# A change to a kernel

A Trainium2 kernel in raw Bass. Each change is traced through the code before it is run; then its result is given, and at the end why.

## The inputs

From the reference program:

~~~python
D_MODEL = 1024
BATCH = 1
SEQ = 512
DEPTH = 2
D_FF = 2816
D_MIX = D_MODEL
HEAD_DIM = 64
N_HEADS = 8
N_KV_HEADS = 2
GROUP = N_HEADS // N_KV_HEADS
ATTN_W = N_HEADS * HEAD_DIM
KV_W = N_KV_HEADS * HEAD_DIM
CONV_CH = D_MIX - ATTN_W
CONV_WIDTH = 31
WINDOW = 128
BLOCK = 128
ROT_DIM = HEAD_DIM // 4
ROPE_THETA = 500000.0
PLE_DIM = 256
EPS = 1e-6
IN_W = ATTN_W + 2 * KV_W + 2 * CONV_CH
SPLITS = (ATTN_W, ATTN_W + KV_W, ATTN_W + 2 * KV_W, ATTN_W + 2 * KV_W + CONV_CH)
N_GDN = 6
N_NSA = 6
N_NSA_KV = 2
NSA_REP = N_NSA // N_NSA_KV
N_SB = 4
D_GDN = N_GDN * HEAD_DIM
D_NSA = N_NSA * HEAD_DIM
D_NSA_KV = N_NSA_KV * HEAD_DIM
D_SB = N_SB * HEAD_DIM
D_MIX_2 = D_GDN + D_NSA + D_SB
GDN_CONV = 4
GDN_CHUNK = 64
CMP_LEN = 32
CMP_STRIDE = 16
CMP_HIDDEN = 128
SEL_BLOCK = 64
SEL_TOPK = 16
WINDOW_2 = 512
Q_BLOCK = 128
FFN_CONV = 3
D_PLE = 256
ROPE_THETA_2 = 10000.0
NEG = -1e30
FORCE_SCORE = 1e4
SPLIT_POINTS = tuple(int(c) for c in np.cumsum(SPLIT_SIZES)[:-1])
def setup_inputs(seed=0):
    out = dict(first_inputs(seed))
    for name, value in second_inputs(seed + 1).items():
        if name != "x":
            out[name + "_2"] = value
    return out
def setup_inputs(seed=0):
    import zlib
    import numpy as np
    out = dict(_drawn_inputs(seed))
    spreads = {}
    factors = {'ffn1_norm': 4.172,
     'attn_out_norm': 2.839,
     'conv_out_norm': 3.582,
     'ffn2_norm': 6.932,
     'ple_norm': 5.36,
     'ln_mix_2': 4.817,
     'gdn_norm_2': 24.156,
     'nsa_pe_k_2': 8.0,
     'nsa_norm_2': 64.0,
     'sb_norm_2': 64.0,
     'ln_ffn_2': 7.29,
     'ln_ple_2': 64.0,
     'ple_norm_2': 180.542,
     'ln_final_2': 167.247,
     'nsa_pe_v_2': 7.651}
    for name, (base, spread) in spreads.items():
        noise = np.random.default_rng([zlib.crc32(name.encode()), seed]).standard_normal(out[name].shape)
        drawn = base * np.exp(spread * noise) if base else spread * noise
        out[name] = jnp.asarray(drawn.astype(out[name].dtype))
    for name, factor in factors.items():
        out[name] = (out[name] * factor).astype(out[name].dtype)
    return out
~~~

## The kernel

This version passes the check below. Parts that the changes do not touch are left out, as marked.

~~~python
import itertools
from contextlib import ExitStack, contextmanager
import numpy as np
import concourse.bass as bass
from concourse import mybir
F32 = mybir.dt.float32
F32R = mybir.dt.float32r
I32 = mybir.dt.int32
ACT = mybir.ActivationFunctionType
ALU = mybir.AluOpType
AX_X = mybir.AxisListType.X
P = 128
T = 512
# ... lines 14 to 25 left out
FFN_UNITS = sum(2 * g + DC for g in GROUPS)
# ... lines 27 to 65 left out
class Layout:
    def __init__(self, nc, start, size):
        self.nc, self.at, self.end = nc, start, start + size
    def __call__(self, name, shape, dt=F32):
        size = 4 * int(np.prod(shape[1:]))
        t = self.nc.alloc_sbuf_tensor_at(name, shape, dt, offset=self.at)
        self.at += (size + 31) // 32 * 32
        assert self.at <= self.end, (name, self.at, self.end)
        return t
CONST = {}
CON_A = 2 * P + 1
def const_columns():
    q = np.arange(P)
    parts = {}
    parts["ident"] = np.eye(P)
    parts["eps"] = np.full((P, 1), EPS)
    parts["mean_d"] = np.full((P, P), 1.0 / D)
    parts["eps2"] = np.full((P, 1), EPS * EPS)
    parts["mean_eps"] = np.full((P, P), EPS / D)
    parts["mean_c"] = np.full((P, P), 1.0 / 512)
    causal = np.where(q[None, :] <= q[:, None], 0.0, NEG)
    parts["band"] = np.concatenate([np.where(q[None, :] > q[:, None], 0.0, NEG), causal], 1)
    r = q % HD
    partner = np.where(r < 8, q + 8, np.where(r < 16, q - 8, q))
    parts["swap1"] = (q[:, None] == partner[None, :]) * 1.0
    f = np.float32(500000.0) ** (-np.arange(0, 16, 2, dtype=np.float32) / np.float32(16))
    parts["freq1"] = np.where(r < 16, f[r % 8], 0.0)[:, None]
    parts["sign1"] = np.where(r < 8, -1.0, np.where(r < 16, 1.0, 0.0))[:, None]
    r2 = q % HD
    parts["swap2"] = (q[:, None] == np.where(r2 < 32, q + 32, q - 32)[None, :]) * 1.0
    f2 = np.float32(10000.0) ** (-np.arange(32, dtype=np.float32) / np.float32(32))
    parts["freq2"] = f2[r2 % 32][:, None]
    parts["sign2"] = np.where(r2 < 32, -1.0, 1.0)[:, None]
    parts["head_sum"] = (q[:, None] // HD == q[None, :] // HD) * 1.0
    parts["causal"] = np.concatenate([np.zeros((P, 3 * P)), causal], 1)
    parts["seen"] = np.where(q[:, None] <= q[None, :], 0.0, NEG)
# ... lines 102 to 107 stand in the diff
        s = 2 ** n
        parts[f"level{n}"] = ((q[:, None] // (2 * s) == q[None, :] // (2 * s)) & (q[:, None] // s % 2 == 0)
                              & (q[None, :] // s % 2 == 1)) * 1.0
    tok = q[:, None] + P * np.arange(NB)[None, :]
    parts["cmp_mask"] = np.where(16 * np.arange(32)[None, None, :] + 31 <= tok[:, :, None], 0.0, NEG).reshape(P, -1)
    parts["cmp_any"] = (tok >= 31) * 1.0
    at, cols = {}, 0
    for k, v in parts.items():
        at[k] = (cols, v.shape[1])
        cols += v.shape[1]
    return at, np.concatenate(list(parts.values()), 1).astype(np.float32)
# ... lines 119 to 127 left out
for _k, _w in [("mix", 8), ("ffn", 8), ("gate", 8), ("ple", 8), ("conv", 36), ("fconv", 132), ("a_log", 1), ("dt", 1),
# ... lines 129 to 133 left out
def build(nc, io, which):
    with ExitStack() as ctx:
# ... lines 136 to 138 left out
        sb = Layout(nc, base, room - 256)
        at, table = const_columns()
        NCONST = table.shape[1]
        h = sb("h", [P, DC, T])
        x_at = sb.at
        xh = sb("xh", [P, DC, T], F32R)
        xl = sb("xl", [P, DC, T], F32R)
        f_at = sb.at
        fh = sb("fh", [P, 8, T], F32R)
        fl = sb("fl", [P, 8, T], F32R)
# ... lines 149 to 154 stand in the diff
        rstd = sb("rstd", [P, T])
        gbuf_at = sb.at
        gbuf = sb("gbuf", [P, T])
        ubuf = sb("ubuf", [P, T])
        sbuf = sb("sbuf", [P, T])
        fbuf = sb("fbuf", [P, T])
        sq = sb("sq", [P, 2, T])
        e_at = sb.at
        e_t = sb("e_t", [P, DC, T])
        gfin = sb("gfin", [P, 24])
        mix_at = sb.at
        small1 = Layout(nc, mix_at, sb.end - mix_at)("small1", [P, NS1])
        small2 = Layout(nc, mix_at, sb.end - mix_at)("small2", [P, NS2])
        acc1 = Layout(nc, f_at, 4096)("acc1", [P, T])
        acc2 = Layout(nc, f_at + 2048, 2048)("acc2", [P, T])
        def c(name):
            a, n = at[name]
            return con[:, a:a + n]
        ps = [ctx.enter_context(nc.psum_tensor(f"ps{k}", [P, 512], F32)) for k in range(8)]
        DB, STAT, BK = ps[0:2], ps[2], ps[3:8]
# ... lines 175 to 180 left out
        def start_block(first, sems):
            with ExitStack() as own:
                s = {n: own.enter_context(nc.semaphore(n)) for n in ["start_in", "start_dve", "start_act"]}
                ids = [v.num for v in s.values()]
                tb = Layout(nc, f_at, 32768)
# ... lines 186 to 189 left out
                with nc.Block() as block:
                    @block.sync
                    def _(sp):
                        n = 2
                        sp.dma_start(posi[:, :], io["pos" + k]).then_inc(s["start_in"], 16)
                        sp.dma_start(con[:, :], io["consts"]).then_inc(s["start_in"], 16)
# ... lines 196 to 253 left out
        def final_norm(gain, out):
            with ExitStack() as own:
                s = {n: own.enter_context(nc.semaphore(n)) for n in ["gain_in", "fin_sq", "fin_sum", "fin_dve", "fin_out"]}
                ids = [v.num for v in s.values()]
                gcol = Layout(nc, f_at, 32768)("gcol" + gain, [P, DC])
# ... lines 259 to 297 left out
        COMMON = ["x_hi", "x_lo",
                  "sq_done", "sq_add", "sq_sum", "stat_read", "act_step", "dve_step", "silu", "ff", "ff_hi", "ff_lo",
# ... lines 300 to 315 left out
        def act_split(act, s, st, i, k):
# ... lines 317 to 319 left out
            nc.scalar.activation(wh[k % 2][:, :], raw[k % 4][:, :], ACT.Copy).then_inc(s["w_hi"], 1)
        def dve_split(dve, s, st, i, k):
            dve.wait_ge(s["w_hi"], i * 4 + (k + 1))
            nc.vector.tensor_tensor(wl[k % 2][:, :], raw[k % 4][:, :], wh[k % 2][:, :].bitcast(F32),
                                    ALU.subtract).then_inc(s["w_lo"], 1)
# ... lines 325 to 355 left out
        def act_tile(act, s, st, j, gain, n, dst=xh):
            scale = 1.0 if isinstance(gain, str) else gain[:, j:j + 1]
            nc.scalar.activation(dst[:, j, :], h[:, j, :], ACT.Copy, scale=scale).then_inc(s["x_hi"], 1)
# ... lines 359 to 383 left out
        def dve_tile(dve, s, st, j, gain, n, hi=xh, lo=xl):
            dve.wait_ge(s["x_hi"], n + 1)
            scale = 1.0 if isinstance(gain, str) else gain[:, j:j + 1]
            nc.vector.scalar_tensor_tensor(lo[:, j, :], h[:, j, :], scale,
                                           hi[:, j, :].bitcast(F32), ALU.mult, ALU.subtract).then_inc(s["x_lo"], 1)
# ... lines 389 to 514 left out
        def act_swiglu(act, s, st, i, k, chunk, n, g8, size):
# ... lines 516 to 520 left out
            nc.scalar.activation(fh[:, chunk, :], fbuf[:, :], ACT.Copy).then_inc(s["ff_hi"], 1)
# ... lines 522 to 524 left out
            v.tensor_tensor(gbuf[:, :], DB[k % 2][:, :], rstd[:, :], ALU.mult).then_inc(s["bank"], 1)
            dve_split(dve, s, st, i, k + 2)
            dve.wait_ge(s["unit"], i * 4 + (k + 2))
            v.tensor_tensor(ubuf[:, :], DB[(k + 1) % 2][:, :], rstd[:, :], ALU.mult).then_inc(s["bank"], 1)
# ... lines 529 to 535 left out
        def block1():
# ... lines 537 to 543 left out
            with ExitStack() as own:
# ... lines 545 to 593 left out
                for layer in range(DEPTH):
# ... lines 595 to 598 left out
                    with nc.Block() as block:
                        @block.sync
                        def _(sp):
                            if first:
                                sp.dma_start(raw[0][:, :], stream(0)[0]).then_inc(s["raw0"], 16)
                                for q in range(4):
                                    sp.dma_start(h[:, 2 * q:2 * q + 2, :], io["x"][:, 2 * q:2 * q + 2])\
                                        .then_inc(s[f"h_in{q}"], 16)
                                    if q == 0:
                                        sp.dma_start(con[:, 0:CON_A], io["consts"][:, 0:CON_A]).then_inc(s["con_a"], 16)
                                for u in range(1, 4):
                                    sp.dma_start(raw[u][:, :], stream(0)[u]).then_inc(s[f"raw{u}"], 16)
                                sp.dma_start(con[:, CON_A:], io["consts"][:, CON_A:]).then_inc(s["con_in"], 16)
# ... lines 612 to 652 left out
                        def _(pe):
                            st = Count()
                            mm = nc.tensor.matmul
# ... lines 656 to 717 left out
                            def values(m):
                                b = m // 4
                                keys = 1 if b == 0 else 2
                                pe.wait_ge(s["pt_ready"], m + 1)
                                if m % 4 == 0 and b >= 2:
                                    pe.wait_ge(s["o_ready"], b - 1)
                                for e in range(2):
                                    hd = m % 4 * 2 + e
                                    for kb in range(keys):
                                        last = mm((BK[3], DB[0])[b % 2][:, hd * HD:(hd + 1) * HD],
                                                  pt[:, m % 2, e, kb * P:(kb + 1) * P],
                                                  v_tok[:, b - keys + 1 + kb, hd // 4 * HD:hd // 4 * HD + HD],
                                                  start=(kb == 0), stop=(kb == keys - 1))
                                last.then_inc(s["pv_mm"], 1)
# ... lines 732 to 780 left out
                            mm(STAT[:, :], c("mean_d"), e_sum, start=True, stop=True).then_inc(s["e_mm"], 1)
# ... lines 782 to 816 left out
                        def _(act):
                            st = Count(w_hi=o + (not first))
                            A = nc.scalar.activation
                            if first:
                                act.dma_start(small[:, :], io["small1"][layer]).then_inc(s["small_in"], 16)
# ... lines 822 to 831 left out
                            act.dma_start(p_t[:, :, :], io["p1"][layer]).then_inc(s["p_in"], 16)
                            done = built = 0
                            for n in range(14):
                                if n < 13:
                                    act_split(act, s, st, 0, o + U1_IN + n + 2)
                                if n < 8 and n % 2 == 0:
                                    act.wait_ge(s["bank"], o + U1_IN + n + 1)
                                    A(sbuf[:, :], v_t[:, :], ACT.Sigmoid).then_inc(s["gate"], 1)
# ... lines 840 to 846 left out
                            A(p_hi[:, :, :], p_t[:, :, :], ACT.Copy).then_inc(s["p_hi"], 1)
# ... lines 848 to 903 left out
                            for q in range(CT):
                                act.wait_ge(s["conv_normed"], q + 1)
                                A(fh[:, 4 + q, :], y[:, q, :], ACT.Copy).then_inc(s["conv_hi"], 1)
# ... lines 907 to 944 left out
                            for n in range(DC):
# ... lines 946 to 948 left out
                                A(sbuf[:, :], DB[n % 2][:, :], ACT.Sigmoid).then_inc(s["sig"], 1)
# ... lines 950 to 960 left out
                        def _(dve):
# ... lines 962 to 976 left out
                                v.tensor_tensor(fbuf[:, :], buf[:, :], cos[:, :], ALU.mult).then_inc(s["dve_step"], 1)
# ... lines 978 to 999 left out
                            for n in range(14):
# ... lines 1001 to 1017 left out
                                if n < 8 and n % 2 == 1:
                                    dve.wait_ge(s["gate"], n // 2 + 1)
# ... lines 1020 to 1064 left out
                            def finish(b):
                                cols = slice(b * H1, (b + 1) * H1)
# ... lines 1067 to 1081 left out
                            def attn_lo(b):
                                dve.wait_ge(s["attn_hi"], b + 1)
                                cols = slice(b * P, (b + 1) * P)
                                v.tensor_tensor(fl[:, 0:4, cols],
                                                TAIL[b][:, :].rearrange("p (c t) -> p c t", c=4),
                                                fh[:, 0:4, cols].bitcast(F32), ALU.subtract).then_inc(s["attn_lo"], 1)
                            scale(0)
                            for m in range(PAIRS):
# ... lines 1090 to 1097 left out
                                if m == 1:
                                    dve.wait_ge(s["p_hi"], 1)
                                    v.tensor_tensor(p_lo[:, :, :], p_t[:, :, :], p_hi[:, :, :].bitcast(F32),
                                                    ALU.subtract).then_inc(s["p_lo"], 1)
# ... lines 1102 to 1113 left out
                                if m == 7:
                                    dve.wait_ge(s["mean_mm"], 1)
                                    for q in range(CT):
                                        v.tensor_tensor(y[:, q, :], y[:, q, :], STAT[:, :], ALU.subtract)\
# ... lines 1118 to 1138 left out
                            for q in range(CT):
                                dve.wait_ge(s["conv_hi"], q + 1)
                                v.tensor_tensor(fl[:, 4 + q, :], y[:, q, :], fh[:, 4 + q, :].bitcast(F32),
                                                ALU.subtract).then_inc(s["conv_lo"], 1)
# ... lines 1143 to 1178 left out
                                v.tensor_tensor(gbuf[:, :], sbuf[:, :], e_t[:, n, :], ALU.mult).then_inc(s["bank"], 1)
# ... lines 1180 to 1188 left out
                    nc.gpsimd.sem_clear(range(min(ids), max(ids) + 1))
                    nc.all_engine_barrier()
        def block2():
# ... lines 1192 to 1198 stand in the diff
                              "z_mm", "z_abs", "z_ln", "z_sp", "e_mm", "e_exp", "sbo_mm", "sb_done",
                              "w1_in", "dup_in", "dup_ready",
                              "hid_zero", "hid_mm", "hid", "cmp_mm", "cmp_kv", "cs_mm", "cs_sub",
# ... lines 1202 to 1205 left out
            with ExitStack() as own:
                s = {n: own.enter_context(nc.semaphore(n)) for n in names}
                ids = [v.num for v in s.values()]
                s.update(flow)
                m = Layout(nc, mix_at, sb.end - mix_at)
                small = small2
                m.at += -(-4 * NS2 // 32) * 32
                gl_ = Layout(nc, m.at, 32768)
                gh, gl = (gl_(f"gate2{n}", [P, DC, T], F32R) for n in ("hi", "lo"))
                small_end = m.at
# ... lines 1216 to 1218 left out
                tok_at = m.at
                tok = m("tok", [P, 4, NB, P])
                rows_t = m("rows_t", [P, T])
                rows_k = m("rows_k", [P, NB, P])
                o_all = Layout(nc, e_at, 16384)("o_all", [P, NB, D])
                cbuf = m("cbuf", [P, 2, T + 3])
                ybuf = m("ybuf", [P, T])
                f = Layout(nc, f_at, 32768)
# ... lines 1227 to 1232 stand in the diff
                    return small[:, o:o + n]
                gtaps = g("conv").rearrange("p (c j) -> p c j", c=9)
                ftaps = g("fconv").rearrange("p (c j) -> p c j", j=3)
# ... lines 1236 to 1241 left out
                def act_conv_pair(act, s, st, i, k, chunk, n, g8, size):
                    w = chunk * 2 + 2 * g8
                    def first_tap(half):
                        act.wait_ge(s["bank"], i * 4 + (k + half + 1))
                        nc.scalar.activation((ybuf, ubuf)[half][:, :], cbuf[:, half, 3:], ACT.Copy,
# ... lines 1247 to 1261 left out
                    nc.scalar.activation(fh[:, chunk, :], fbuf[:, :], ACT.Copy).then_inc(s["ff_hi"], 1)
                def dve_conv_pair(dve, s, st, i, k, chunk, n, g8, size):
                    v = nc.vector
                    w = chunk * 2 + 2 * g8
                    def remainder(chunk, n):
                        dve.wait_ge(s["ff_hi"], n + 1)
                        v.tensor_tensor(fl[:, chunk, :], fbuf[:, :], fh[:, chunk, :].bitcast(F32), ALU.subtract)\
# ... lines 1269 to 1297 left out
                a = Layout(nc, x_at, 32768)
                hd2 = lambda layout_, name: [layout_(f"{name}{n}", [P, NB, P]) for n in range(2)]
                a_at = a.at
# ... lines 1301 to 1303 left out
                p_l = Layout(nc, a_at, 8192)
                p_hi = p_l("p_hi2", [P, 2, T], F32R)
                p_lo = p_l("p_lo2", [P, 2, T], F32R)
                tri_t = [hd2(a, "tri_t"), hd2(Layout(nc, tok_at, 4096), "tri_u")]
                b2_ = Layout(nc, gbuf_at, 12288)
# ... lines 1309 to 1314 left out
                eg, egl, bet, beg = (tiny[:, n * 24:(n + 1) * 24].rearrange("p (b h) -> p b h", b=NB) for n in range(4))
                last = tiny[:, 96:108].rearrange("p (t b) -> p t b", t=3)
                hsum = tiny[:, 200:264].rearrange("p (b h) -> p b h", b=NB)
                gate_w = tiny[:, 128:200].rearrange("p (b c) -> p b c", b=NB)
                g6 = rows_t[0:6, :]
                ALL = slice(0, P)
                def by_head(ap):
                    return ap.rearrange("p b (h d) -> p b h d", d=HD)
                def col_bc(ap, shape):
                    return ap.unsqueeze(len(shape) - 1).to_broadcast(shape)
                def col_bc_mid(ap):
                    return ap.unsqueeze(2).to_broadcast([P, 2, HN, 32])
                soft, ones = cbuf[0:6, 0, 3:], cbuf[0:6, 1, 3:]
                def pe_rows(pe, s):
                    mm, tr = nc.tensor.matmul, nc.tensor.transpose
                    pe.wait_ge(s["g_rows"], 1)
                    for b in range(NB):
                        tr(BK[2][:, b * P:(b + 1) * P], rows_t[:, b * P:(b + 1) * P], c("ident"))
                    for t in range(GT):
                        ins = mm(BK[3][:, 4 * t:4 * t + 4], c("pick2")[0:6, t * P:(t + 1) * P], g6[:, P - 1::P],
                                 start=True, stop=True)
                    ins.then_inc(s["rows_mm"], 1)
# ... lines 1337 to 1345 stand in the diff
                    st.up("act_step")
# ... lines 1347 to 1352 stand in the diff
                    A(eg, rows_k[:, :, 0:6], ACT.Exp).then_inc(s["act_step"], 1)
                    st.up("act_step")
                    A(egl, rows_k[:, :, 96:102], ACT.Exp).then_inc(s["tok_exp"], 1)
                    A(last, BK[3][:, 0:12].rearrange("p (t b) -> p t b", t=3), ACT.Exp).then_inc(s["last_exp"], 1)
                def dve_soft(dve, s, st):
                    v = nc.vector
                    dve.wait_ge(s["bank"], o + 1)
                    v.tensor_scalar(soft, rows_t[0:6, :], g("dt")[0:6, :], None, ALU.add)\
# ... lines 1361 to 1364 left out
                def dve_rows(dve, s, st):
# ... lines 1366 to 1375 left out
                    for b in range(NB):
                        v.tensor_tensor_scan(g6[:, blk_of(b)], ones[:, blk_of(b)], soft[:, blk_of(b)],
# ... lines 1378 to 1380 left out
                    gb = g6.rearrange("p (b t) -> p b t", b=NB)
                    v.tensor_tensor(rows_t[96:102, :].rearrange("p (b t) -> p b t", b=NB),
                                    gb[:, :, P - 1:P].to_broadcast([6, NB, P]), gb, ALU.subtract)\
                        .then_inc(s["g_rows"], 1)
                def dve_row_toks(dve, s, st):
                    v = nc.vector
                    dve.wait_ge(s["rows_mm"], 1)
# ... lines 1388 to 1400 stand in the diff
                SQUARES = {1: 3, 2: 4, 4: 5, 8: 6, 10: 0, 15: 7, 16: 1}
                SQ_ORDER = (3, 4, 5, 6, 0, 7, 1, 2)
                cl = Layout(nc, f_at + 18432, 14336)
# ... lines 1404 to 1408 left out
                def blk_of(b):
                    return slice(b * P, (b + 1) * P)
# ... lines 1411 to 1418 left out
                def pre_reader(t, i):
                    if i < READS:
                        return "pre_read", READS * t + i + 1
# ... lines 1422 to 1427 stand in the diff
                    back = 4 if t == 0 else 1
                    if (t, i) == (1, 0):
                        pe.wait_ge(s["pre_read"], READS)
                    if i >= back or t:
# ... lines 1432 to 1441 stand in the diff
                        for b in range(NB):
                            ins = mm(bank[:, blk_of(b)], qkv[r, 3 + t, blk_of(b)],
                                     kb_t[r, blk_of(b)] if i % 2 else qkv[r, t, blk_of(b)], start=True, stop=True)
                    elif i < 9:
# ... lines 1446 to 1452 stand in the diff
                        for b in range(NB):
                            ins = tr(bank[:, blk_of(b)], tri_t[t % 2][hd][:, b, :], c("ident"))
                    ins.then_inc(s["pre_mm"], 1)
                def dve_pre(dve, s, st, t, i):
                    v = nc.vector
                    sh = [P, NB, 2, HD]
                    h2 = slice(2 * t, 2 * t + 2)
# ... lines 1460 to 1464 left out
                    elif i < 3:
                        for b in range(NB):
                            ins = v.scalar_tensor_tensor(dec[i - 1][:, b, :], bank[:, blk_of(b)],
                                                         rows_k[:, b, 2 * t + i - 1:2 * t + i], c("seen"),
                                                         ALU.subtract, ALU.add)
# ... lines 1470 to 1482 left out
                    elif i == 8:
                        v.tensor_tensor(heads4(qkv[:, 6 + t, :]), heads4(bank), col_bc(bet[:, :, h2], sh), ALU.mult)\
                            .then_inc(s["pre_read"], 1)
                def dve_tri0(dve, s, st, t):
                    for hd in range(2):
                        dve.wait_ge(s["low0"], 2 * t + hd + 1)
                        nc.vector.tensor_tensor(tri_t[t % 2][hd][:, :, :],
                                                c("ident").unsqueeze(1).to_broadcast([P, NB, P]), dec[hd][:, :, :],
                                                ALU.subtract).then_inc(s["tri0"], 1)
# ... lines 1492 to 1500 left out
                def act_tri0(act, s, st, t):
                    for hd in range(2):
                        act.wait_ge(s["pre_mm"], PIECES * t + 11 + hd)
                        nc.scalar.activation(tri[hd][:, :, :], view(pre_bank(t, 10 + hd)), ACT.Copy)\
# ... lines 1505 to 1528 left out
                def act_mid(act, s, st, t, lv):
                    for hd in range(2):
# ... lines 1531 to 1534 left out
                        nc.scalar.activation(mid[hd][:, :, :], view(DB[hd]), ACT.Copy).then_inc(s["u_ready"], 1)
                def act_turned(act, s, st, t, lv):
                    for hd in range(2):
                        act.wait_ge(s["tt_mm"], (t * (LEVELS - 1) + lv - 1) * 2 + hd + 1)
                        nc.scalar.activation(tri[hd][:, :, :], view(DB[hd]), ACT.Copy).then_inc(s["tri_ready"], 1)
                def dve_upper(dve, s, st, t, lv):
                    for hd in range(2):
                        dve.wait_ge(s["v_mm"], turn(t, lv, hd) + 1)
                        x = tri_t[t % 2][hd]
                        nc.vector.tensor_tensor(x[:, :, :], x[:, :, :], view(DB[hd]), ALU.subtract)\
# ... lines 1545 to 1559 left out
                def pe_uw(pe, s, t):
# ... lines 1561 to 1565 left out
                    for hd in range(2):
                        cols = slice(hd * HD, hd * HD + HD)
# ... lines 1568 to 1596 left out
                def dve_new(dve, s, st, t, b):
                    dve.wait_ge(s["vn_mm"], 3 * t + b)
                    nc.vector.tensor_tensor(u_k[:, b, :], u_k[:, b, :], BK[2][:, 0:P], ALU.subtract)\
# ... lines 1600 to 1612 left out
                def pe_sb_logits(pe, s, hd):
                    mm = nc.tensor.matmul
# ... lines 1615 to 1670 left out
                def act_sb_late(act, s, st, phase):
                    hd, k = divmod(phase, 4)
                    if k == 0 and hd < HS:
                        act.wait_ge(s["z_abs"], 3 * hd + 3)
                        nc.scalar.activation(az[:, :], az[:, :], ACT.Exp, scale=-1.0).then_inc(s["act_step"], 1)
                        act.wait_ge(s["act_step"], st.up("act_step"))
# ... lines 1677 to 1747 left out
                def pe_cmp(pe, s):
                    mm = nc.tensor.matmul
# ... lines 1750 to 1777 left out
                def pe_cmp_out(pe, s, qb):
                    mm = nc.tensor.matmul
# ... lines 1780 to 1822 left out
                def act_dup(act, s):
                    act.wait_ge(s["post_done"], 1)
                    act.wait_ge(s["bank"], o + 3)
                    for k in range(2):
                        src = roped[:, 0, :] if k == 0 else vc_t[:, :]
                        for gr in range(2):
                            for half in range(2):
                                act.dma_start(dup[k][half * HD:half * HD + HD, gr, :],
                                              src[gr * HD:gr * HD + HD, :]).then_inc(s["dup_in"], 16)
                def act_hidden(act, s, st):
# ... lines 1833 to 1835 left out
                    A(hid[:, 0:2, 0:NCMP], BK[4][:, 0:62].rearrange("p (g n) -> p g n", g=2), ACT.Silu)\
                        .then_inc(s["act_step"], 1)
                    act.wait_ge(s["act_step"], st.up("act_step"))
# ... lines 1839 to 1846 left out
                def act_cmp_copy(act, s, st):
                    act.wait_ge(s["ct_mm"], 1)
                    nc.scalar.activation(et_a[:, :], BK[3][:, :], ACT.Copy).then_inc(s["ct_ready"], 1)
# ... lines 1850 to 1856 left out
                def dve_dup(dve, s, st, k):
                    dve.wait_ge(s["dup_in"], 128)
# ... lines 1859 to 1874 left out
                def dve_cmp(dve, s, st):
# ... lines 1876 to 1879 left out
                        v.tensor_copy(kc2[r, gr, 0:NCMP], STAT[r, 0:NCMP]).then_inc(s["dve_step"], 1)
                        st.up("dve_step")
                    for q in range(4):
                        r = slice(32 * q, 32 * q + 32)
                        v.tensor_copy(v_a[r, q, :], STAT[r, 64:128]).then_inc(s["dve_step"], 1)
                        st.up("dve_step")
                    v.tensor_copy(v_b2[0:32, 0, :], STAT[0:32, 64:128]).then_inc(s["dve_step"], 1)
                    st.up("dve_step")
                    v.tensor_copy(v_b2[32:64, 1, :], STAT[32:64, 64:128]).then_inc(s["cmp_kv"], 1)
                def dve_cmp_scores(dve, s, st):
                    v = nc.vector
                    for b in range(2):
# ... lines 1892 to 1898 left out
                        v.tensor_reduce(mx_c[:, 12 * b:12 * b + 12], flat, AX_X, ALU.max).then_inc(s["dve_step"], 1)
                        dve.wait_ge(s["dve_step"], st.up("dve_step"))
                        v.tensor_tensor(flat, flat, col_bc(mx_c[:, 12 * b:12 * b + 12], [P, 12, 32]), ALU.subtract)\
                            .then_inc(s["cs_sub"], 1)
                wc = wgt_c.rearrange("p (q r g) -> p q r g", q=NB, r=3)
                def dve_cmp_turn(dve, s, st):
# ... lines 1905 to 1911 left out
                    v.tensor_tensor(wc, wc, gate_w[:, :, 0:HN].rearrange("p q (g r) -> p q r g", g=2), ALU.mult)\
# ... lines 1913 to 1942 left out
                def dve_out(dve, s, st, m_):
# ... lines 1944 to 1949 left out
                    v.tensor_tensor(wgt[:, 0:HN], wgt[:, 0:HN], gate_w[:, qb, HN * (kind + 1):HN * (kind + 2)],
# ... lines 1951 to 1991 left out
                def act_hi(act, s, st, p_):
                    q = HEADS[p_]
                    if q < GT:
                        act.wait_ge(s["mix_gate"], q + 1)
                        nc.scalar.activation(fh[:, q, :], gated(q), ACT.Copy).then_inc(s["mix_hi"], 1)
                    else:
                        act.wait_ge(s["o_mm"], p_ + 1)
                        nc.scalar.activation(fh[:, q, :], H_BANK[p_ % 3][:, :], ACT.Copy,
                                             scale=g("head_norm")[:, q:q + 1]).then_inc(s["mix_hi"], 1)
                def dve_lo(dve, s, st, p_):
                    q = HEADS[p_]
                    dve.wait_ge(s["mix_hi"], p_ + 1)
                    if q < GT:
                        nc.vector.tensor_tensor(fl[:, q, :], gated(q), fh[:, q, :].bitcast(F32), ALU.subtract)\
                            .then_inc(s["mix_lo"], 1)
                    else:
                        nc.vector.scalar_tensor_tensor(fl[:, q, :], H_BANK[p_ % 3][:, :], g("head_norm")[:, q:q + 1],
                                                       fh[:, q, :].bitcast(F32), ALU.mult, ALU.subtract)\
                            .then_inc(s["mix_lo"], 1)
                def pe_ple(pe, s, n):
                    mm = nc.tensor.matmul
# ... lines 2013 to 2019 left out
                    for q in range(2):
                        col = (n % 4 * 2 + q) * P
                        w_h, w_l = wh[u % 2][:, col:col + P], wl[u % 2][:, col:col + P]
                        mm(PLE_BANK[n % 2][:, :], w_h, p_hi[:, q, :], start=(q == 0), stop=False)
                        mm(PLE_BANK[n % 2][:, :], w_h, p_lo[:, q, :], start=False, stop=False)
                        ins = mm(PLE_BANK[n % 2][:, :], w_l, p_hi[:, q, :], start=False, stop=(q == 1))
                    ins.then_inc(s[ple_mm(n)[0]], 1)
                def pe_mix(pe, s):
# ... lines 2028 to 2033 stand in the diff
                        pe_pre(pe, s, 0, i)
                    pe_sb(pe, s, 0)
                    for i in range(3, PIECES):
# ... lines 2037 to 2089 left out
                def act_mix(act, s, st):
# ... lines 2091 to 2098 left out
                    for t in range(GT):
                        for lv in range(1, LEVELS + 1):
# ... lines 2101 to 2117 left out
                            if slot == 14:
                                act.dma_start(p_t[:, :, :], io["p2"][layer]).then_inc(s["p_in"], 16)
# ... lines 2120 to 2125 left out
                    A(p_hi[:, :, :], p_t[:, :, :], ACT.Copy).then_inc(s["p_hi"], 1)
# ... lines 2127 to 2215 left out
                for layer in range(DEPTH):
                    i_block = blocks.index((2, layer))
                    o, first = at_unit[i_block], i_block == 0
                    after = layer + 1 < DEPTH
                    joined = which == 0 and layer == 0
                    made, sums = DC * first, first
                    with nc.Block() as block:
# ... lines 2223 to 2246 left out
                        def _(pe):
                            st = Count()
                            mm = nc.tensor.matmul
                            def post(p_):
# ... lines 2251 to 2258 left out
                                if kind == "rope":
                                    ins = mm(BK[p_ % 2][:, :], c("swap2"), buf[:, :], start=True, stop=True)
# ... lines 2261 to 2265 left out
                            for n in range(len(IN2)):
# ... lines 2267 to 2270 left out
                                for q in range(DC):
# ... lines 2272 to 2274 left out
                                    if n == 0 and q == 4 and joined:
                                        mm(BK[0][:, :], c("mean_d"), acc2[:, :], start=True, stop=False)
                                        mm(BK[0][:, :], c("mean_eps"), acc1[:, :], start=False, stop=True)
# ... lines 2278 to 2302 left out
                                if 0 <= q < 6:
# ... lines 2304 to 2306 left out
                                    mm(BK[0][:, :], c("head_sum"), sq[:, q % 2, :], start=True, stop=True)\
# ... lines 2308 to 2329 left out
                        def _(act):
                            st = Count(w_hi=o + (not first))
                            A = nc.scalar.activation
                            if first:
                                act.dma_start(small[:, :], io["small2"][layer]).then_inc(s["small_in"], 16)
# ... lines 2335 to 2339 left out
                            for n in range(len(IN2)):
# ... lines 2341 to 2348 left out
                                if n == 0:
                                    act.dma_start(w1k[:, :, :], io["w1c"][layer, 0]).then_inc(s["w1_in"], 16)
                                    act.dma_start(w1v[:, :, :], io["w1c"][layer, 1]).then_inc(s["w1_in"], 16)
                                if n == 1:
                                    act_rows(act, s, st)
# ... lines 2354 to 2359 stand in the diff
                                    act_cmp_copy(act, s, st)
                                if n == 15:
                                    act_item(act, s, st, 0)
# ... lines 2363 to 2365 left out
                                if 0 <= arg < 9:
# ... lines 2367 to 2369 left out
                                    A(ybuf[:, :], cbuf[:, arg % 2, 3:], ACT.Copy, scale=gtaps[:, arg, 3:4])\
# ... lines 2371 to 2417 left out
                            act_ffn(act, s, st, o + U2_FFN, 0, g("gate"), made + 8, made + 16, act_conv_pair, 3,
                                    3, gh)
                            if after:
                                act.wait_ge(s["x_lo"], made + 16)
                                act.dma_start(small[:, :], io["small2"][layer + 1]).then_inc(s["small_in"], 16)
# ... lines 2423 to 2428 left out
                            for n in range(DC):
# ... lines 2430 to 2434 left out
                                A(sbuf[:, :], (gbuf, ubuf)[n % 2][:, :], ACT.Sigmoid).then_inc(s["sig"], 1)
# ... lines 2436 to 2444 left out
                        def _(dve):
# ... lines 2446 to 2475 left out
                            def evict(n):
# ... lines 2477 to 2484 left out
                                else:
                                    dst = {"rows": rows_t[:, :], "conv": cbuf[:, arg % 2, 3:], "z": z_t[:, arg % 3, :],
# ... lines 2487 to 2492 left out
                                    v.tensor_tensor(dst, src, rstd[:, :], ALU.mult).then_inc(s["bank"], 1)
# ... lines 2494 to 2511 left out
                            for n in range(len(IN2)):
# ... lines 2513 to 2540 left out
                                    dve_rows(dve, s, st)
                                if n == 4:
                                    dve_row_toks(dve, s, st)
# ... lines 2544 to 2549 stand in the diff
                                if 0 <= n - 1 - CONV_AT < 9:
                                    taps(n - 1 - CONV_AT)
# ... lines 2552 to 2593 left out
                            dve_ffn(dve, s, st, o + U2_FFN, 0, g("gate"), made + 8, 1.0, dve_conv_pair, 3, gh, gl)
# ... lines 2595 to 2630 left out
def tiles(w):
    L, K, N = w.shape
    return w.reshape(L, K // P, P, N // P, P).transpose(0, 3, 2, 1, 4).reshape(L, N // P, P, K // P * P)
def ffn_stream(gate_up, down):
    gu, parts, at = tiles(gate_up), [], 0
    for n in GROUPS:
        for j in range(at, at + n):
            parts += [gu[:, j:j + 1], gu[:, FC + j:FC + j + 1]]
        d = tiles(down[:, at * P:(at + n) * P])
        parts.append(np.pad(d, ((0, 0), (0, 0), (0, 0), (0, UW - n * P))))
        at += n
    return parts
def ple_stream(w):
    t = tiles(w)
    L = t.shape[0]
    return [t.reshape(L, 2, 4, P, 2 * P).transpose(0, 1, 3, 2, 4).reshape(L, 2, P, UW)]
def cols(v):
    return v.reshape(v.shape[0], -1, P).transpose(0, 2, 1)
def rows(v):
    return np.broadcast_to(v[:, None, :], (v.shape[0], P, v.shape[1]))
def layout(i, which):
# ... lines 2652 to 2672 left out
    if which in (0, 2):
        w = i["w_in_2"]
        edges = np.cumsum([0, 384, 384, 384, 384, 6, 6, 384] + [128] * 6 + [18, 256, 256, 256])
# ... lines 2676 to 2682 stand in the diff
            + ple_stream(i["w_ple_2"]) + [tiles(i["w_out_2"])] + ffn_stream(i["w_up_2"], i["w_down_2"])
            + [tiles(i["w_ple_gate_2"])], 1)
        conv = i["gdn_conv_2"].transpose(0, 2, 1).reshape(DEPTH, 9, P, 4).transpose(0, 2, 1, 3).reshape(DEPTH, P, 36)
        fc = i["ffn_conv_2"].transpose(0, 2, 1).reshape(DEPTH, 2, FC, P, 3).transpose(0, 3, 2, 1, 4)
        head = lambda v: np.pad(v, ((0, 0), (0, P - 6)))[:, :, None]
# ... lines 2688 to 2702 left out
def kernel(**inputs):
# ... lines 2704 to 2707 left out
    io = {k[3:]: nc.dram_tensor(k, v.shape, mybir.dt.from_np(v.dtype), kind="ExternalInput").ap()
# ... lines 2709 to 2714 left out
~~~

## The check

Each version is built for the chip and then run in the instruction-level simulator with its race detector on. The run must end, and the outputs must be finite and agree with the reference within bounds. A version can fail by a data race, a semaphore race, a deadlock, NaN or inf, wrong values, a read of memory that it has not written, or a refusal by the build. The simulator fills memory that was never written with NaN and refuses most reads of bytes that still belong to an earlier tile. The race detector takes semaphore waits and drains, with what follows from them, as order. Queue order serves between TensorE's matmuls and transposes, except in the row-tile case below; on another engine it does not order a compute instruction's write after an earlier compute instruction's read, whatever the distance. It also counts as data races, when nothing orders them, two engines on one PSUM bank and 32-partition quadrant, reads included; two matmuls from different row tiles of one tiling mode into one bank and quadrant; and two Pool instructions in which different Q7 cores both read or both write the same 16 partitions, the cores being counted from each operand's start partition. A wait on an engine's compute instruction covers its earlier compute instructions. Most reads of SBUF or PSUM bytes last written under another tensor's name are refused, padding included.

## Change 1, to the kernel above

~~~diff
--- before.py
+++ after.py
@@ -102,6 +102,7 @@
     parts["before"] = np.where(q[:, None] < q[None, :], 0.0, NEG)
     parts["neg_tri"] = np.where(q[:, None] >= q[None, :], -1.0, 0.0)
     parts["neg_one"] = np.full((P, P), -1.0)
+    parts["pad"] = np.zeros((P, -sum(v.shape[1] for v in parts.values()) % 8))
     parts["pick"] = np.concatenate([np.repeat((q % 32 == h)[:, None] * 1.0, P, 1) for h in range(6)], 1)
     parts["pick2"] = np.concatenate([(q[:, None] % 32 == 2 * t + q[None, :] // HD) * 1.0 for t in range(3)], 1)
     for n in range(LEVELS + 1):
@@ -149,6 +150,7 @@
         raw = [sb(f"raw{k}", [P, UW]) for k in range(4)]
         wh = [sb(f"wh{k}", [P, UW], F32R) for k in range(2)]
         wl = [sb(f"wl{k}", [P, UW], F32R) for k in range(2)]
+        con_at = sb.at
         con = sb("con", [P, NCONST])
         cos = sb("cos", [P, T])
         sin = sb("sin", [P, T])
@@ -1192,7 +1194,7 @@
             names = COMMON + ["tap0", "conv_done", "z_ready", "post_mm", "post_done", "p_in", "p_hi", "p_lo",
                               "ple_mm", "ple_ev", "sig", "out_done", "gate_conv",
                               "l2_mm", "l2_root", "l2_done", "l2_sq", "sp_a", "g_rows", "g_exp",
-                              "rows_mm", "tok_ready", "tok_exp", "last_exp", "kb_ready",
+                              "rows_mm", "row_hi", "row_lo", "tok_ready", "tok_exp", "last_exp", "kb_ready",
                               "pre_mm", "pre_read", "dec", "low0", "tri0", "eg_ready", "qg_ready",
                               "b_ready", "u_mm", "u_ready", "v_mm", "inv_ready", "tt_mm", "tri_ready",
                               "uw_mm", "uw_ready", "vn_mm", "vn_ready", "os_mm", "s_state", "o_copy",
@@ -1227,6 +1229,8 @@
                 qkv = f("qkv", [P, 9, T])
                 roped = f("roped", [P, 6, T])
                 vc_t = f("vc_t", [P, T])
+                pick_r = Layout(nc, con_at + 4 * at["pick"][0], 9 * 4 * P)("pick_r", [P, 9 * P], F32R)
+                rows_s = Layout(nc, f.at - 2048, 2048)("rows_s", [P, T], F32R)
                 p_t = Layout(nc, small_end + 6144, 4096)("p_t2", [P, 2, T])
                 def g(name):
                     o, n = SMALL2[name]
@@ -1337,9 +1341,9 @@
                 def act_rows(act, s, st):
                     A = nc.scalar.activation
                     act.wait_ge(s["bank"], o + 1)
-                    A(rows_t[32:38, :], rows_t[32:38, :], ACT.Sigmoid).then_inc(s["act_step"], 1)
+                    A(rows_t[64:70, :], rows_t[64:70, :], ACT.Sigmoid).then_inc(s["act_step"], 1)
                     st.up("act_step")
-                    A(rows_t[64:82, :], rows_t[64:82, :], ACT.Sigmoid).then_inc(s["act_step"], 1)
+                    A(rows_t[32:50, :], rows_t[32:50, :], ACT.Sigmoid).then_inc(s["act_step"], 1)
                     st.up("act_step")
                     act.wait_ge(s["sp_a"], 1)
                     A(ybuf[0:6, :], ybuf[0:6, :], ACT.Exp).then_inc(s["act_step"], 1)
@@ -1347,6 +1351,18 @@
                     A(tiny[0:6, 110:111], g("a_log")[0:6, :], ACT.Exp).then_inc(s["act_step"], 1)
                     act.wait_ge(s["act_step"], st.up("act_step"))
                     A(ybuf[0:6, :], ybuf[0:6, :], ACT.Ln, bias=1.0).then_inc(s["g_exp"], 1)
+                def act_row_hi(act, s):
+                    act.wait_ge(s["g_rows"], 1)
+                    act.wait_ge(s["rows_mm"], 1)
+                    x, y = at["pick"][0], at["pick2"][0]
+                    nc.scalar.activation(pick_r[:, :], con[:, x:y + 3 * P], ACT.Copy).then_inc(s["row_hi"], 1)
+                    act.wait_ge(s["dup_in"], 128)
+                    nc.scalar.activation(rows_s[0:96, :], rows_t[0:96, :], ACT.Copy).then_inc(s["row_hi"], 1)
+                def dve_row_lo(dve, s):
+                    dve.wait_ge(s["row_hi"], 2)
+                    for r in (0, 64):
+                        nc.vector.tensor_tensor(rows_s[r + 32:r + 64, :], rows_t[r:r + 32, :],
+                                                rows_s[r:r + 32, :].bitcast(F32), ALU.subtract).then_inc(s["row_lo"], 1)
                 def act_row_exps(act, s, st):
                     A = nc.scalar.activation
                     act.wait_ge(s["tok_ready"], 1)
@@ -1388,13 +1404,14 @@
                     v.tensor_copy(rows_k[:, :, :], BK[2][:, :].rearrange("p (b f) -> p b f", b=NB))\
                         .then_inc(s["tok_ready"], 1)
                     dve.wait_ge(s["tok_ready"], 1)
-                    v.tensor_copy(bet, rows_k[:, :, 32:38]).then_inc(s["dve_step"], 1)
+                    v.tensor_copy(bet, rows_k[:, :, 64:70]).then_inc(s["dve_step"], 1)
                     st.up("dve_step")
-                    v.tensor_copy(gate_w, rows_k[:, :, 64:82]).then_inc(s["dve_step"], 1)
+                    v.tensor_copy(gate_w, rows_k[:, :, 32:50]).then_inc(s["dve_step"], 1)
                     dve.wait_ge(s["dve_step"], st.up("dve_step"))
                     dve.wait_ge(s["tok_exp"], 1)
                     v.tensor_tensor(beg, bet, eg, ALU.mult).then_inc(s["kb_ready"], 1)
                 PIECES, READS = 12, 9
+                G_ROWS, B_ROWS = slice(0, 64), slice(64, P)
                 OFF = [0, 512, 896, 1152, 1280]
                 HEADS = (3, 4, 6, 7, 0, 1, 5, 2)
                 HSUM = {0: 0, 1: 2, 3: 4, 4: 6, 5: 8, 6: 10, 7: 12, 2: 14}
@@ -1422,6 +1439,9 @@
                     if i == READS:
                         return "eg_ready", t + 1
                     return "tri_ready", PIECES * t + i - READS
+                def picked(name, n, r):
+                    first_col = at[name][0] - at["pick"][0] + n * P
+                    return pick_r[r, first_col:first_col + P]
                 def pe_pre(pe, s, t, i):
                     mm, tr = nc.tensor.matmul, nc.tensor.transpose
                     bank = pre_bank(t, i)
@@ -1432,10 +1452,10 @@
                         name, value = pre_reader(t, i - back) if i >= back else pre_reader(t - 1, i - back + PIECES)
                         pe.wait_ge(s[name], value)
                     if i == 0:
-                        ins = mm(bank[:, :], c("pick2")[32:38, t * P:(t + 1) * P], rows_t[32:38, :], start=True, stop=True)
+                        ins = mm(bank[:, :], picked("pick2", t, B_ROWS), rows_s[B_ROWS, :], start=True, stop=True)
                     elif i < 3:
                         hd = 2 * t + i - 1
-                        ins = mm(bank[:, :], c("pick")[0:6, hd * P:(hd + 1) * P], g6, start=True, stop=True)
+                        ins = mm(bank[:, :], picked("pick", hd, G_ROWS), rows_s[G_ROWS, :], start=True, stop=True)
                     elif i < 7:
                         r = slice((i - 3) // 2 * HD, (i - 3) // 2 * HD + HD)
                         pe.wait_ge(s["pre_read"], READS * t + 1)
@@ -1446,7 +1466,7 @@
                         for b in range(NB):
                             ins = tr(bank[:, blk_of(b)], qkv[:, (3 if i == 7 else 6) + t, blk_of(b)], c("ident"))
                     elif i == 9:
-                        ins = mm(bank[:, :], c("pick2")[0:6, t * P:(t + 1) * P], g6, start=True, stop=True)
+                        ins = mm(bank[:, :], picked("pick2", t, G_ROWS), rows_s[G_ROWS, :], start=True, stop=True)
                     else:
                         hd = i - 10
                         pe.wait_ge(s["tri0"], 2 * t + hd + 1)
@@ -2028,6 +2048,7 @@
                     pe.wait_ge(s["l2_done"], 6)
                     pe.wait_ge(s["z_ready"], 4)
                     pe.wait_ge(s["last_exp"], 1)
+                    pe.wait_ge(s["row_lo"], 2)
                     pe.wait_ge(s["kb_ready"], 1)
                     pe.wait_ge(s["bank"], o + len(IN2))
                     for i in range(3):
@@ -2354,6 +2375,8 @@
                                 if n == 4:
                                     act_row_exps(act, s, st)
                                     act_dup(act, s)
+                                if n == 6:
+                                    act_row_hi(act, s)
                                 if n == 9:
                                     act_hidden(act, s, st)
                                 if n == 13:
@@ -2544,6 +2567,7 @@
                                 if n in (6, 7):
                                     dve_dup(dve, s, st, n - 6)
                                 if n == 8:
+                                    dve_row_lo(dve, s)
                                     dve_zero(dve, s, st)
                                 if n == 10:
                                     dve_cmp(dve, s, st)
@@ -2676,7 +2700,7 @@
         part = [w[:, :, x:y] for x, y in zip(edges[:-1], edges[1:])]
         gq, gk, gv, gz, ga, gb, nq, kc, vc, ks, vs, kw, vw, gate, sq, sk, sv = part
         rows_w = np.zeros((DEPTH, D, P), w.dtype)
-        rows_w[:, :, 0:6], rows_w[:, :, 32:38], rows_w[:, :, 64:82] = ga, gb, gate
+        rows_w[:, :, 0:6], rows_w[:, :, 64:70], rows_w[:, :, 32:50] = ga, gb, gate
         nq = nq.reshape(DEPTH, D, 2, 3, HD).transpose(0, 1, 3, 2, 4).reshape(DEPTH, D, 384)
         a["w2"] = np.concatenate(
             [tiles(x) for x in (rows_w, kc, vc, ks, vs, kw, vw, nq, gq, gk, gv, gz, sq, sk, sv)]
~~~

### Trace

1. The diff, hunk by hunk.
- `parts["pad"]`: zero columns before `pick`, shifting later offsets in `con`.
- `con_at`: records the byte address of `con`.
- New semaphores `row_hi`, `row_lo`.
- `pick_r` [128, 1152] F32R placed over the `pick`/`pick2` columns of `con`; `rows_s` [128, 512] F32R at `f.at - 2048`, the bytes of `vc_t`.
- `act_rows`: the Sigmoid rows move to 64:70 (beta) and 32:50 (gates).
- `act_row_hi`: ScalarE copies `con` into `pick_r` and `rows_t[0:96]` into `rows_s[0:96]`. `dve_row_lo`: two VectorE subtracts into `rows_s`.
- `dve_row_toks`: `bet`, `gate_w` read the new columns of `rows_k`.
- `G_ROWS`, `B_ROWS`, `picked`.
- `pe_pre` i = 0, 1, 2, 9 now multiply `pick_r` by `rows_s` over 64 partitions.
- `pe_mix` waits `row_lo >= 2`.
- `act_row_hi` at n == 6, `dve_row_lo` at n == 8.
- `rows_w` columns swapped to match.

2. Padding. Columns before `pad`: ident 128, eps 1, mean_d 128, eps2 1, mean_eps 128, mean_c 128, band 256, swap1 128, freq1 1, sign1 1, swap2 128, freq2 1, sign2 1, head_sum 128, causal 512, seen 128, before 128, neg_tri 128, neg_one 128 = 2182. `-2182 % 8` = 2, so `pick` starts at column 2184, byte 8736 = 273 × 32. `pick` is 768 wide and `pick2` 384, together 1152 = 9 × 128; `x:y + 3 * P` is 2184:3336, width 1152. Sizes agree with the 4608-byte layout. `con` grows by 8 bytes; the total cannot be formed from the printed lines.

3. Row placement. `ga` stays at 0:6, `gb` goes to 64:70, `gate` (18 wide) to 32:50. The Sigmoids, `bet` and `gate_w` use the same ranges. `rows_t[96:102]` and `egl` are untouched. All starts are multiples of 32. The four moved places are consistent with each other.

4. Arithmetic of the split. After `act_row_hi`, `rows_s[0:96]` is the high part. r = 0 writes `rows_s[32:64]` = `rows_t[0:32]` − hi, overwriting the gate rows there; r = 64 writes `rows_s[96:128]` from rows 64:96. `pick` selects `q % 32 == h`, so over `G_ROWS` rows h and 32 + h add: hi + lo of g. Over `B_ROWS`, `pick2` selects rows 64 + k and 96 + k, k ≤ 5: hi + lo of beta. Rows 6:32, 50:64, 70:96 come from zero weight columns, written by `dst = rows_t[:, :]`, so they are finite and meet zero selectors. The values are right if the reads are allowed.

5. Legality of `dve_row_lo`. Both SBUF inputs start at partition r (0, then 64), the same quadrant; only the output is shifted by 32. The Trainium skill, "VectorE: DVE Perf Modes", states that the compiler refuses differing start partitions among the SBUF inputs; the output is not in that comparison. The matmul operands both start at 0 or both at 64 and both are F32R. No refusal follows from these lines.

6. Semaphores, one layer. `row_hi` reaches 1 after the `pick_r` copy and 2 after the `rows_s` copy; VectorE waits for 2. `row_lo` reaches 2; TensorE waits for 2, which covers both copies through VectorE's wait. `act_row_hi` waits `g_rows >= 1`, `rows_mm >= 1`, `dup_in >= 128` (8 DMAs × 16, issued by ScalarE itself at n == 4). Could ScalarE at n == 6 block the weight splits TensorE needs? `rows_mm` was already implied at n == 4 by `tok_ready`, and `dup_in` depends only on issued DMAs. No cycle forms. The clear of these semaphores between layers is left out; both sit in `names` and so in `ids`.

7. `pick_r` write against the earlier read. `pe_rows` reads `c("pick2")[0:6, ...]`, and its last matmul increments `rows_mm`; `act.wait_ge(s["rows_mm"], 1)` orders the overwrite after it. The copy is in place with identical addresses on both sides. Within layer 0 this closes.

8. `rows_s` over `vc_t`. Offsets: `qkv` 18432, `roped` 12288, `vc_t` 2048, so `f.at - 2048` = f_at + 30720, exactly `vc_t`. Its reader `act_dup` is covered by `act.wait_ge(s["dup_in"], 128)`. `cl` spans f_at + 18432 to + 32768 and so includes these bytes; its tensors are left out, as is `dve_zero`, so any later overlap cannot be settled here. In layer 1 `vc_t` is presumably rewritten by `evict`, whose destination table is only partly printed.

9. Ownership of the `con` bytes across layers. `for layer in range(DEPTH):` runs the block twice, DEPTH = 2, and both `pe_rows` and `act_row_hi` run each time.
- Layer 0: columns 2184:3336 were last written by the DMA into `con`. `pe_rows` reads `c("pick2")`, which is `con[:, 2952:3336]`: written under `con`, allowed. `act_row_hi` then writes all 128 partitions of those 4608 bytes as `pick_r[:, :]`.
- Layer 1: `pe_rows` is unchanged and again reads `c("pick2")[0:6, t * P:(t + 1) * P]`; for t = 0 that is `con[0:6, 2952:3080]`. The last writer was `pick_r`, another tensor's name.
Does anything write those columns as `con` in between? The printed loads are `sp.dma_start(con[:, :], io["consts"])` in `start_block` and the two in `block1` under `if first:`; all precede block 2. The diff adds no reload, and the old kernel never overwrote `con`. The sync part of block 2's loop is left out. On the printed lines, the layer 1 read takes bytes last written under `pick_r`, which the check refuses. `con[:, x:y + 3 * P]` in `act_row_hi` would meet the same refusal later in layer 1.

10. Row tiles. i = 0 now uses rows 64:128 and i = 1, 2, 9 rows 0:64, 64-row tiles like the neighbours at i = 3 to 6. The Trainium skill, "PSUM — Partial Sum Buffer", forbids different row tiles in one bank at once. `pre_bank` is left out; reuse of a bank is guarded by `pe.wait_ge(s[name], value)` on the reader of piece `i - back`, which itself waited on that matmul. For (0, 0) the earlier user of the bank is not visible, so a conflict remains possible but is not shown.

11. Gates and beta. `gate_w` is taken from `rows_k`, a transpose of `rows_t`, not from `rows_s`, so the overwrite of `rows_s[32:64]` loses nothing. `rows_t` is only read by the new code, after `g_rows` and ScalarE's own `act_step` wait in `act_rows`.

12. Weighing. Steps 2 to 7 close. Steps 8 and 10 leave possible faults in layer 0 that rest on omitted lines. Step 9 is certain on every schedule: the values in those bytes are still 0 and 1, but the name is `pick_r`. The forecast is that layer 0 of block 2 runs clean and the simulator refuses the `c("pick2")` read of `pe_rows` in layer 1, as bytes belonging to another tensor.

Verdict before the run: it reads memory that it has not written, or goes out of bounds (chance of passing: 10 in 100).

### Result

The version read memory that it had not written, or went out of bounds.

~~~text
RuntimeError: Attempt to read data for sbuf tensor con_62 (id: 20) accessed memory that's potentially conflicting with
  - pick_r_15428 (line 71, 
~~~

## Trying a fix

Step 9 found this fault: `con_62` is `con`, and `pick_r_15428` is the tensor laid over its `pick` columns; line 71 is `Layout`'s allocation, and the message is cut there. After layer 0, both `pe_rows` and the copy in `act_row_hi` must read the bytes as `pick_r`.

~~~diff
--- before.py
+++ after.py
@@ -1336,5 +1336,8 @@
                         tr(BK[2][:, b * P:(b + 1) * P], rows_t[:, b * P:(b + 1) * P], c("ident"))
                     for t in range(GT):
-                        ins = mm(BK[3][:, 4 * t:4 * t + 4], c("pick2")[0:6, t * P:(t + 1) * P], g6[:, P - 1::P],
+                        sel = c("pick2")[0:6, t * P:(t + 1) * P]
+                        if layer > 0:
+                            sel = picked("pick2", t, slice(0, 6)).bitcast(F32)
+                        ins = mm(BK[3][:, 4 * t:4 * t + 4], sel, g6[:, P - 1::P],
                                  start=True, stop=True)
                     ins.then_inc(s["rows_mm"], 1)
@@ -1356,5 +1359,6 @@
                     act.wait_ge(s["rows_mm"], 1)
                     x, y = at["pick"][0], at["pick2"][0]
-                    nc.scalar.activation(pick_r[:, :], con[:, x:y + 3 * P], ACT.Copy).then_inc(s["row_hi"], 1)
+                    src = con[:, x:y + 3 * P] if layer == 0 else pick_r[:, :].bitcast(F32)
+                    nc.scalar.activation(pick_r[:, :], src, ACT.Copy).then_inc(s["row_hi"], 1)
                     act.wait_ge(s["dup_in"], 128)
                     nc.scalar.activation(rows_s[0:96, :], rows_t[0:96, :], ACT.Copy).then_inc(s["row_hi"], 1)
~~~

Layer 0 still reads `con`, written by the DMA; layer 1 reads the same 0 and 1 values as `pick_r`, viewed as F32. The `row_hi` counts stay 1 and 2, and `rows_mm` still orders the overwrite after `pe_rows`. No space is added. The remaining risk is a left-out reader of the `pick` columns under `con`, or a later fault in layer 1 that the refusal hid; both look less likely than a pass. Chance of passing: 82 in 100.

The patched version passed the check.

The run confirms that the refusal is gone and that no later fault showed; the patched version was not run on a chip. Both new reads address the same bytes as before, so the patch only quiets the check. It adds and removes no wait. "both `pe_rows` and the copy in `act_row_hi` must read the bytes as `pick_r`" is too strong: the copy could be left out in layer 1, with the wait on `row_hi` lowered there.

## Why change 1 failed

The check refuses most reads of bytes last written under another tensor's name, this matmul operand's among them, whatever values they hold. Before the change no printed line rewrote those columns of `con` under another name, so the same `pe_rows` line was safe in both layers.

Only the checker objects: the columns hold 0 and 1, copied in place, and the write waits on `rows_mm`, so the layer 1 read would likely get the same values (not run on a chip).

The trace in hindsight. Step 9 decided it, by the right cause. The message names neither the layer nor the instruction; the `pe_rows` read in layer 1 is likely the refused one, since the copy in `act_row_hi` stands behind the wait on `rows_mm`. The counts 2182, 2184, 8736, 1152, 2952:3336 and 30720 recount correctly.

Step 9 rested on left-out sync lines holding no reload of those columns; the message and the passing run agree with that. Step 8 guessed that `evict` rewrites `vc_t` and could not see the tensors of `cl`; step 10 could not see `pre_bank`. The patched version keeps `rows_s` over `vc_t` and the same `pe_pre` matmuls, so the check accepts both.

To carry over. When a change lays a new tensor over bytes of another tensor and writes it, list every read of those bytes under the old name that comes after the write with no write under the old name in between. In a loop, trace the second trip as well, the copy's own source included.
